# Second half of the sliding-window attention's output projection rewritten as a seven-product block multiplication, with its weight plan, activation factors and accumulation into x

A Trainium2 kernel in Tile, reviewed for correctness before it was run.

## The reference

~~~python
import math
import jax, jax.numpy as jnp
from jax import lax
import numpy as np
D_MODEL = 1024
BATCH = 1
SEQ = 512
DEPTH = 2
DEC_BATCH = 1
DEC_SEQ = 256
PAST_LEN = 128
N_MIXERS = 3
D_FF = 2816
NORM_EPS = 1e-6
HG_HEADS = 8
HG_KDIM = D_MODEL // HG_HEADS
HG_VDIM = D_MODEL // HG_HEADS
HG_CHUNK = 64
SW_HEADS = 16
SW_KV_HEADS = 4
SW_HEAD_DIM = D_MODEL // SW_HEADS
SW_WINDOW = 128
SW_BLOCK = 128
ROPE_THETA = 500000.0
ROPE_DIMS = SW_HEAD_DIM // 4
GRID_W = 64
NA_HEADS = 16
NA_HEAD_DIM = D_MODEL // NA_HEADS
NA_MAX_ROWS = 8
NA_COLS = 16
NA_QCOLS = 16
NA_KSPAN = NA_QCOLS + NA_COLS
N_LAYERS_A = len(range(0, DEPTH, N_MIXERS))
N_LAYERS_B = len(range(1, DEPTH, N_MIXERS))
N_LAYERS_C = len(range(2, DEPTH, N_MIXERS))
kernel_name = "hybrid_hgrn2_swa_natten_macaron_encoder"
F32 = jnp.float32
def rmsnorm(x, g):
    xf = x.astype(F32)
    y = xf * lax.rsqrt(jnp.mean(xf * xf, axis=-1, keepdims=True) + NORM_EPS)
    return (y * g.astype(F32)).astype(x.dtype)
def swiglu_ffn(x, w1, w2):
    gate, up = jnp.split(x @ w1, 2, axis=-1)
    return (jax.nn.silu(gate) * up) @ w2
def gla_chunk_scan(q, k, v, logf):
    B, T, H, K = q.shape
    V = v.shape[-1]
    C = HG_CHUNK
    N = T // C
    def to_chunks(a):
        return jnp.moveaxis(a.reshape(B, N, C, H, a.shape[-1]), 1, 0)
    qc, kc, vc, fc = to_chunks(q), to_chunks(k), to_chunks(v), to_chunks(logf)
    incl = jnp.asarray(np.tril(np.ones((C, C), dtype=bool)))
    def step(S, inp):
        qi, ki, vi, fi = inp
        qf, kf, vf = qi.astype(F32), ki.astype(F32), vi.astype(F32)
        b = jnp.cumsum(fi.astype(F32), axis=1)
        o_inter = jnp.einsum('bchk,bhkv->bchv', qf * jnp.exp(b), S)
        rel = b[:, :, None] - b[:, None, :]
        rel = jnp.where(incl[None, :, :, None, None], rel, -jnp.inf)
        A = jnp.einsum('bthk,btshk,bshk->bhts', qf, jnp.exp(rel), kf)
        o_intra = jnp.einsum('bhts,bshv->bthv', A, vf)
        b_end = b[:, -1]
        k_dec = kf * jnp.exp(b_end[:, None] - b)
        S_new = jnp.exp(b_end)[..., None] * S + jnp.einsum('bchk,bchv->bhkv', k_dec, vf)
        return S_new, (o_inter + o_intra).astype(v.dtype)
    S0 = jnp.zeros((B, H, K, V), F32)
    _, o = lax.scan(step, S0, (qc, kc, vc, fc))
    return jnp.moveaxis(o, 0, 1).reshape(B, T, H, V)
def hgrn2_mixer(x, w_in, w_o, g_norm, lb):
    B, T, _ = x.shape
    H, K, V = HG_HEADS, HG_KDIM, HG_VDIM
    q, i, g, f_fw, f_bw = jnp.split(x @ w_in, 5, axis=-1)
    q = q.reshape(B, T, H, K)
    i = i.reshape(B, T, H, V)
    def gates(fpre, lbd):
        lbd = lbd.astype(F32)
        f = lbd + (1.0 - lbd) * jax.nn.sigmoid(fpre.astype(F32))
        logf = jnp.log(f).reshape(B, T, H, K)
        k = (1.0 - f).reshape(B, T, H, K).astype(x.dtype)
        return k, logf
    k_f, logf_f = gates(f_fw, lb[0])
    k_b, logf_b = gates(f_bw, lb[1])
    o_fwd = gla_chunk_scan(q, k_f, i, logf_f)
    rev = lambda a: jnp.flip(a, axis=1)
    o_bwd = rev(gla_chunk_scan(rev(q), rev(k_b), rev(i), rev(logf_b)))
    o = (o_fwd + o_bwd).astype(F32)
    o = o * lax.rsqrt(jnp.mean(o * o, axis=-1, keepdims=True) + NORM_EPS)
    o = o * g_norm.astype(F32).reshape(H, V)
    o = o.reshape(B, T, H * V).astype(x.dtype) * jax.nn.silu(g)
    return o @ w_o
def rope_partial(x):
    T = x.shape[1]
    half = ROPE_DIMS // 2
    inv = jnp.exp(-jnp.arange(half, dtype=F32) * (2.0 / ROPE_DIMS) * math.log(ROPE_THETA))
    ang = jnp.arange(T, dtype=F32)[:, None] * inv[None, :]
    cos = jnp.cos(ang)[None, :, None, :]
    sin = jnp.sin(ang)[None, :, None, :]
    xr = x[..., :ROPE_DIMS].astype(F32)
    x1, x2 = xr[..., :half], xr[..., half:]
    rot = jnp.concatenate([x1 * cos - x2 * sin, x2 * cos + x1 * sin], axis=-1)
    return jnp.concatenate([rot.astype(x.dtype), x[..., ROPE_DIMS:]], axis=-1)
def window_gqa_mixer(x, w_qkv, w_o, sinks):
    B, T, _ = x.shape
    Hq, Hk, d = SW_HEADS, SW_KV_HEADS, SW_HEAD_DIM
    G = Hq // Hk
    L = SW_BLOCK
    nb = T // L
    q, k, v = jnp.split(x @ w_qkv, [Hq * d, Hq * d + Hk * d], axis=-1)
    q = rope_partial(q.reshape(B, T, Hq, d))
    k = rope_partial(k.reshape(B, T, Hk, d))
    v = v.reshape(B, T, Hk, d)
    pad = ((0, 0), (L, L), (0, 0), (0, 0))
    kb = jnp.pad(k, pad).reshape(B, nb + 2, L, Hk, d)
    vb = jnp.pad(v, pad).reshape(B, nb + 2, L, Hk, d)
    kband = jnp.concatenate([kb[:, :-2], kb[:, 1:-1], kb[:, 2:]], axis=2)
    vband = jnp.concatenate([vb[:, :-2], vb[:, 1:-1], vb[:, 2:]], axis=2)
    qb = q.reshape(B, nb, L, Hk, G, d)
    s = jnp.einsum('bnqhgd,bnkhd->bnhgqk', qb, kband).astype(F32) * (d ** -0.5)
    qpos = np.arange(nb)[:, None, None] * L + np.arange(L)[None, :, None]
    kpos = (np.arange(nb)[:, None, None] - 1) * L + np.arange(3 * L)[None, None, :]
    mask = (np.abs(kpos - qpos) <= SW_WINDOW) & (kpos >= 0) & (kpos < T)
    s = jnp.where(jnp.asarray(mask)[None, :, None, None], s, -jnp.inf)
    sink = sinks.astype(F32).reshape(Hk, G)[None, None, :, :, None, None]
    m = jnp.maximum(jnp.max(s, axis=-1, keepdims=True), sink)
    p = jnp.exp(s - m)
    denom = jnp.sum(p, axis=-1, keepdims=True) + jnp.exp(sink - m)
    o = jnp.einsum('bnhgqk,bnkhd->bnqhgd', (p / denom).astype(v.dtype), vband)
    return o.reshape(B, T, Hq * d) @ w_o
def neighbourhood_mixer(x, w_qkv, w_o, rpb):
    B, T, _ = x.shape
    H, d = NA_HEADS, NA_HEAD_DIM
    rows = T // GRID_W
    kr = min(NA_MAX_ROWS, rows)
    q, k, v = jnp.split(x @ w_qkv, 3, axis=-1)
    qg = q.reshape(B, rows, GRID_W, H, d)
    kg = k.reshape(B, rows, GRID_W, H, d)
    vg = v.reshape(B, rows, GRID_W, H, d)
    nqb = GRID_W // NA_QCOLS
    col_start = np.clip(np.arange(nqb) * NA_QCOLS - NA_COLS // 2, 0, GRID_W - NA_KSPAN)
    col_idx = col_start[:, None] + np.arange(NA_KSPAN)[None, :]
    qcol = np.arange(nqb)[:, None] * NA_QCOLS + np.arange(NA_QCOLS)[None, :]
    cs = np.clip(qcol - NA_COLS // 2, 0, GRID_W - NA_COLS)
    kcol = col_idx[:, None, :]
    col_valid = (kcol >= cs[..., None]) & (kcol < cs[..., None] + NA_COLS)
    dc = np.clip(kcol - qcol[..., None], -(NA_COLS - 1), NA_COLS - 1) + NA_COLS - 1
    bias_c = rpb.astype(F32)[:, :, dc]
    bias_c = jnp.where(jnp.asarray(col_valid)[None, None], bias_c, -jnp.inf)
    scale = d ** -0.5
    def row_block(r):
        rs = jnp.clip(r - kr // 2, 0, rows - kr)
        k_rows = lax.dynamic_slice_in_dim(kg, rs, kr, axis=1)
        v_rows = lax.dynamic_slice_in_dim(vg, rs, kr, axis=1)
        k_blk = k_rows[:, :, col_idx]
        v_blk = v_rows[:, :, col_idx]
        q_row = lax.dynamic_index_in_dim(qg, r, axis=1, keepdims=False)
        q_row = q_row.reshape(B, nqb, NA_QCOLS, H, d)
        s = jnp.einsum('bjqhd,bajchd->bhjqac', q_row, k_blk).astype(F32) * scale
        dr = rs + jnp.arange(kr) - r + NA_MAX_ROWS - 1
        bias = jnp.transpose(bias_c[:, dr], (0, 2, 3, 1, 4))
        s = s + bias[None]
        shp = s.shape
        p = jax.nn.softmax(s.reshape(shp[:4] + (kr * NA_KSPAN,)), axis=-1).reshape(shp)
        o = jnp.einsum('bhjqac,bajchd->bjqhd', p.astype(v.dtype), v_blk)
        return o.reshape(B, GRID_W, H * d)
    o = lax.map(row_block, jnp.arange(rows))
    o = jnp.moveaxis(o, 0, 1).reshape(B, T, H * d)
    return o @ w_o
def run_trunk(x, norm_g, final_norm_g, ffn_w1, ffn_w2, hg_w_in, hg_w_o, hg_g_norm, lb_all,
              sw_w_qkv, sw_w_o, sw_sinks, na_w_qkv, na_w_o, na_rpb):
    ia = ib = ic = 0
    for li in range(DEPTH):
        x = x + 0.5 * swiglu_ffn(rmsnorm(x, norm_g[li, 0]), ffn_w1[li, 0], ffn_w2[li, 0])
        h = rmsnorm(x, norm_g[li, 1])
        kind = li % N_MIXERS
        if kind == 0:
            mix = hgrn2_mixer(h, hg_w_in[ia], hg_w_o[ia], hg_g_norm[ia], lb_all[:, li])
            ia += 1
        elif kind == 1:
            mix = window_gqa_mixer(h, sw_w_qkv[ib], sw_w_o[ib], sw_sinks[ib])
            ib += 1
        else:
            mix = neighbourhood_mixer(h, na_w_qkv[ic], na_w_o[ic], na_rpb[ic])
            ic += 1
        x = x + mix
        x = x + 0.5 * swiglu_ffn(rmsnorm(x, norm_g[li, 2]), ffn_w1[li, 1], ffn_w2[li, 1])
    return rmsnorm(x, final_norm_g)
def setup_inputs(seed: int = 0) -> dict:
    key = jax.random.key(seed)
    ks = jax.random.split(key, 20)
    D = D_MODEL
    nrm = lambda k, shape, s: jax.random.normal(k, shape, F32) * s
    return {
        "x_prompt": nrm(ks[0], (BATCH, SEQ, D), 1.0),
        "x_sample": nrm(ks[1], (DEC_BATCH, DEC_SEQ, D), 1.0),
        "norm_g": 1.0 + nrm(ks[2], (DEPTH, 3, D), 0.02),
        "final_norm_g": 1.0 + nrm(ks[3], (D,), 0.02),
        "ffn_w1": nrm(ks[4], (DEPTH, 2, D, 2 * D_FF), D ** -0.5),
        "ffn_w2": nrm(ks[5], (DEPTH, 2, D_FF, D), D_FF ** -0.5),
        "hg_w_in": nrm(ks[6], (N_LAYERS_A, D, 5 * D), D ** -0.5),
        "hg_w_o": nrm(ks[7], (N_LAYERS_A, HG_HEADS * HG_VDIM, D), (HG_HEADS * HG_VDIM) ** -0.5),
        "hg_g_norm": 1.0 + nrm(ks[8], (N_LAYERS_A, HG_HEADS * HG_VDIM), 0.02),
        "hg_lb": nrm(ks[9], (2, DEPTH, HG_HEADS * HG_KDIM), 0.5),
        "sw_w_qkv": nrm(ks[10], (N_LAYERS_B, D, (SW_HEADS + 2 * SW_KV_HEADS) * SW_HEAD_DIM), D ** -0.5),
        "sw_w_o": nrm(ks[11], (N_LAYERS_B, SW_HEADS * SW_HEAD_DIM, D), (SW_HEADS * SW_HEAD_DIM) ** -0.5),
        "sw_sinks": nrm(ks[12], (N_LAYERS_B, SW_HEADS), 0.5),
        "na_w_qkv": nrm(ks[13], (N_LAYERS_C, D, 3 * NA_HEADS * NA_HEAD_DIM), D ** -0.5),
        "na_w_o": nrm(ks[14], (N_LAYERS_C, NA_HEADS * NA_HEAD_DIM, D), (NA_HEADS * NA_HEAD_DIM) ** -0.5),
        "na_rpb": nrm(ks[15], (N_LAYERS_C, NA_HEADS, 2 * NA_MAX_ROWS - 1, 2 * NA_COLS - 1), 0.1),
    }
def reference(x_prompt, x_sample, norm_g, final_norm_g, ffn_w1, ffn_w2, hg_w_in, hg_w_o,
              hg_g_norm, hg_lb, sw_w_qkv, sw_w_o, sw_sinks, na_w_qkv, na_w_o, na_rpb):
    lb_sm = jax.nn.softmax(hg_lb.astype(F32), axis=1)
    lb_all = jnp.cumsum(lb_sm, axis=1) - lb_sm[:, :1]
    y_prompt = run_trunk(x_prompt, norm_g, final_norm_g, ffn_w1, ffn_w2, hg_w_in, hg_w_o,
                         hg_g_norm, lb_all, sw_w_qkv, sw_w_o, sw_sinks, na_w_qkv, na_w_o, na_rpb)
    y_sample = run_trunk(x_sample, norm_g, final_norm_g, ffn_w1, ffn_w2, hg_w_in, hg_w_o,
                         hg_g_norm, lb_all, sw_w_qkv, sw_w_o, sw_sinks, na_w_qkv, na_w_o, na_rpb)
    return (y_prompt, y_sample)
_drawn_inputs = setup_inputs
def setup_inputs(seed=0):
    import zlib
    import numpy as np
    out = dict(_drawn_inputs(seed))
    spreads = {}
    factors = {'final_norm_g': 27.012,
     'hg_g_norm': 50.97,
     'sw_sinks': 200.0,
     'sw_w_qkv': 5.433,
     'sw_w_o': 5.441}
    for name, (base, spread) in spreads.items():
        noise = np.random.default_rng([zlib.crc32(name.encode()), seed]).standard_normal(out[name].shape)
        drawn = base * np.exp(spread * noise) if base else spread * noise
        out[name] = __import__('jax').numpy.asarray(drawn.astype(out[name].dtype))
    for name, factor in factors.items():
        out[name] = (out[name] * factor).astype(out[name].dtype)
    return out
~~~

## The kernel before

This version passed the check below.

Parts that the change does not touch are left out, as marked.

~~~python
import itertools
import math
from contextlib import ExitStack, nullcontext
import concourse.bass as bass
import concourse.tile as tile
from concourse import mybir
from concourse._compat import with_exitstack
F32 = mybir.dt.float32
F32R = mybir.dt.float32r
U8 = mybir.dt.uint8
AF = mybir.ActivationFunctionType
ALU = mybir.AluOpType
AX = mybir.AxisListType
P = 128
D = 1024
DFF = 2816
NC = D // P
NF = DFF // P
TA, TB = 512, 256
T = TA + TB
NBLK = T // P
EPS = 1e-6
HEADS = 8
LEVELS = 7
KV = 4
GQ = 4
HD = 64
RD = 16
NEG = -3.0e38
SEQS = ((0, TA), (TA, TB))
H = T // 2
HB = H // P
EARLY = (("f0", 0, 0), ("f0", 0, 1))
PLAIN = {"f0": 2, "f1": 1, "f2": 1, "f3": 1}
GATED = 2
GROUPS = (NF - 2) // 4
WBUFS = 8
RAWBUFS = 4
SLOTS = 21
RING = 1024
PACKED = 1
UP = ("p1", "p7", "p2", "p5", "p4", "p6", "p3")
OPEN = ("p1", "p2", "p7", "p3", "p6", "p5", "p4")
TOK = ("p1", "p2", "p7", "p6", "p5", "p4", "p3")
TCHAIN = {"p2": "p1", "p4": "p5", "p3": "p7"}
OUT = ("p1", "p2", "p3", "p7", "p6", "p4", "p5")
LEAD = ((0, 0), (0, 3), (0, 4), (1, 0))
DOWN = ("p1", "p2", "p5", "p4", "p7", "p6", "p3")
LAST = ("p1", "p2", "p6", "p7", "p4", "p5", "p3")
TAIL = (("b00", "b10"), ("t3", "t2"), ("t4", "t1"), ("b11",))
FACTOR = {"p1": "b00", "p2": "b10", "p3": "b11", "p4": "t4", "p5": "t1", "p6": "t2", "p7": "t3"}
UPF = {"p1": "b01", "p2": "b11", "p3": "b10", "p4": "s4", "p5": "s3", "p6": "s2", "p7": "s1"}
class Trunk:
    def __init__(self, ctx, tc, consts):
        self.tc, self.nc = tc, tc.nc
        pool = lambda name, **kw: ctx.enter_context(tc.tile_pool(name=name, bufs=1, **kw))
# ... lines 57 to 73 left out
    def ps(self, n=512):
        t = self.pp.tile([P, 512], F32, tag="ps", name=self.name("ps"), bufs=8)
        return t[:, :n]
    def tmp(self, n, dt=F32):
        tag, bufs, size = ("tA", 8, TA) if n > TB else ("tB", 2, TB)
        t = self.tp.tile([P, size], dt, tag=tag, name=self.name(tag), bufs=bufs)
        return t[:, :n]
    def big(self, shape, dt=F32):
        return self.ap.tile(shape, dt, tag="big", name=self.name("big"), bufs=SLOTS)
    def stat(self, n, bufs=16):
        t = self.sp.tile([P, 8], F32, tag="stat", name=self.name("stat"), bufs=bufs)
        return t[:, :n]
    def xt(self):
        return self.xp.tile([P, D], F32, tag="x", name=self.name("x"), bufs=NBLK)
    def pairs(self, tiles):
        return [[(t[:, 0, lo : lo + n], t[:, 1, lo : lo + n]) for t in tiles] for lo, n in SEQS]
    def setup(self, consts):
# ... lines 91 to 93 left out
        self.eps = cp.tile([P, 1], F32, name="eps")
# ... lines 95 to 103 left out
        self.identr = cp.tile([P, P], F32R, name="ident_r")
# ... lines 105 to 114 left out
        self.cols = cp.tile([P, n], F32, name="cols")
        nc.vector.tensor_copy(self.cols, pt)
    def load_tables(self):
        nc, cp = self.nc, self.cp
        sinks = self.consts[5]
        self.nsinks = cp.tile([P, KV * GQ], F32, name="nsinks")
        nc.scalar.dma_start(self.nsinks, sinks.partition_broadcast(P))
        nc.gpsimd.tensor_scalar(self.nsinks, self.nsinks, -1.0, 1.0, ALU.mult, ALU.mult)
    def load_masks(self):
        raw = self.big([P, LEVELS + 1, P])
        self.masks = self.tp.tile([P, LEVELS + 1, P], U8, tag="tB", name=self.name("masks"), bufs=2)
        self.nc.scalar.dma_start(raw, self.consts[1])
        self.nc.gpsimd.tensor_copy(self.masks, raw)
    def load_bands(self):
# ... lines 129 to 132 left out
        self.nc.scalar.dma_start(self.band, self.consts[3])
    def plan(self, key, src, shape):
        self.queue.append((key, (src,), shape, None))
    def plan_quad(self, key, srcs, shape, order, more=None):
        self.queue.append((key, srcs, shape, order))
        self.more[key] = more
    def into(self, out, src):
        self.nc.gpsimd.dma_start(out, src, accum_op=ALU.add)
    def load_next(self):
# ... lines 142 to 146 left out
        for i in (2, 3, 0, 1) if len(srcs) == 4 else range(len(srcs)):
            src = srcs[i]
            t = self.wp.tile([P, 1024], F32, tag="wr", name=self.name("wr"), bufs=RAWBUFS)
# ... lines 150 to 170 left out
    def wtile(self):
        return self.wp.tile([P, 1024], F32R, tag="w", name=self.name("w"), bufs=WBUFS)
# ... lines 173 to 182 left out
    def quad_steps(self, key, raws, srcs, order):
# ... lines 184 to 197 left out
        for i, src in enumerate(three):
            t = self.wp.tile([P, 512], F32, tag="s3", name=self.name("s3"), bufs=2)
# ... lines 200 to 204 left out
        if order == OPEN:
            self.into(s3[1], a21)
        def split(name, srcs, eng=None):
            if up:
                w = self.wtile()
# ... lines 210 to 239 left out
        return [(1 if up else 2, lambda name=name: step(name), gated(i)) for i, name in enumerate(order)]
    def tail_steps(self, key, srcs, order):
        nc = self.nc
        got = {}
# ... lines 244 to 262 left out
    def tok_steps(self, key, srcs, order):
        nc = self.nc
        flat = lambda t: t.rearrange("p a b -> p (a b)")
        def fetch(src):
            t = self.wp.tile([P, 1024], F32, tag="wr", name=self.name("wr"), bufs=RAWBUFS)
# ... lines 268 to 275 left out
        s3 = [
            [self.wp.tile([P, 512], F32, tag="s3", name=self.name("s3"), bufs=2) for _ in range(2)],
# ... lines 278 to 301 left out
    def stage_next(self):
# ... lines 303 to 311 left out
        while self.queue and sum(inuse(e) for e in self.loaded) + len(self.queue[0][1]) <= RAWBUFS:
            self.load_next()
    def take(self, key):
        while key not in self.staged:
            self.stage_next()
        return self.staged[key][:2]
    def release(self, key):
        self.held -= self.staged.pop(key)[2]
    def done(self, key):
        self.release(key)
        self.ahead()
# ... lines 323 to 330 left out
    def later(self, *steps):
        self.deferred += steps
    def run_later(self, n=1):
        for _ in range(min(n, len(self.deferred))):
            self.deferred.pop(0)()
    def mm3(self, out, a, b, first, last):
# ... lines 337 to 339 left out
        nc.tensor.matmul(out, a[1], b[0], start=False, stop=last)
    def split(self, src, hi, lo):
        self.last_hi = self.nc.scalar.copy(hi, src).ins
        self.last_lo = self.nc.vector.tensor_sub(lo, src, hi.bitcast(F32)).ins
    def load_x(self, srcs):
        nc = self.nc
        self.x = [None] * NBLK
# ... lines 347 to 393 left out
    def first_turns(self):
# ... lines 395 to 400 left out
        for m, pt in enumerate(pts):
# ... lines 402 to 410 left out
            if m == 3:
                with self.tc.issue_after(self.last_hi):
                    self.stage_next()
    def turn(self, half, part, row):
        nc = self.nc
        feeds_ffn = row != 4
# ... lines 417 to 435 left out
        if feeds_ffn:
            for kp in range(2):
                self.put(f"b{part}{half}", kp, self.tn[(part, half)][:, kp])
    def block(self, part, half, k):
        if (part, half) not in self.tn:
            self.tn[(part, half)] = self.big([P, 2, 2, H])
# ... lines 442 to 447 left out
    def operand(self, name, k, ops=None):
        t = (ops or self.ops)[(name, k // 2)]
        return t[:, k % 2, 0, :], t[:, k % 2, 1, :]
    def mix(self, b11, b12, b21, b22, put, early=False):
        sub = self.nc.vector.tensor_sub
        sub(b22, b12, b22)
# ... lines 454 to 467 left out
        put("t2", b11)
    def sums(self):
        tiles = lambda kp: [self.tn[(i // 2, i % 2)][:, kp] for i in range(4)]
        third = [tiles(kp)[3] for kp in range(2)]
# ... lines 472 to 510 left out
    def spill_factors(self):
        self.kept = {}
        for name in ("t3", "t2", "t1", "t4"):
            for kp in range(2):
                t = self.kept[(name, kp)] = self.dp.tile([P, 4 * H], F32, name=self.name("kept"))
# ... lines 516 to 520 left out
    xn = [None] * NBLK
    def after_block(self, b, row):
        if row is None:
            self.final_block(b)
# ... lines 525 to 553 left out
    def up_plain(self, tag, j, half, between, at):
# ... lines 555 to 567 left out
        return pss
    def gated(self, pss, act=None, dve=None):
        t = self.tmp(H)
        with self.tc.issue_after(act) if act else nullcontext():
# ... lines 572 to 686 left out
    def down_quad(self, tag, g, hid):
# ... lines 688 to 696 left out
        for name in DOWN:
# ... lines 698 to 719 left out
            self.done((tag, "down", g, name))
    def down_last(self, tag, hid, tail, next_row):
        nc = self.nc
        cols = lambda b, c: self.x[b][:, c * 512 : (c + 1) * 512]
# ... lines 724 to 765 left out
    def add_x(self, x, ps, c):
        if c == 1.0:
            self.nc.vector.tensor_add(x, ps, x)
        else:
            self.nc.vector.scalar_tensor_tensor(x, ps, c, x, ALU.mult, ALU.add)
    def ffn(self, tag, next_row):
        for g in range(GROUPS):
            hid = {}
# ... lines 774 to 819 left out
    def spill_x(self):
        self.spill = self.dp.tile([NBLK, P, D], F32, name=self.name("spill"))
# ... lines 822 to 869 left out
    @staticmethod
    def drain(it):
        for _ in it:
            pass
    def lower_bounds(self, row0):
        nc = self.nc
        a = self.cols[:, row0 : row0 + 32].rearrange("p (d l h) -> p d l h", d=2, l=2)
        buf = self.cp.tile([P, 6, 2, HEADS], F32, name="lb_buf")
# ... lines 878 to 949 left out
    def hgrn_gates(self, h, hd):
# ... lines 951 to 953 left out
        for d in range(2):
            fd, j = f[:, 1 - d, :], slice(h, h + 1)
            nc.vector.tensor_scalar(fd, fd, self.om_lb[:, d, j], self.lb[:, d, j], ALU.mult, ALU.add)
            nc.scalar.activation(k[:, d, :], fd, AF.Identity, bias=1.0, scale=-1.0)
            nc.vector.tensor_mul(q[:, 1 - d, :], qs, fd)
# ... lines 959 to 962 left out
    def scan_scores(self, pss, lhs, rhs):
        nc = self.nc
        for b in range(NBLK):
            s, i = (0, b) if b < 4 else (1, b - 4)
            nc.tensor.matmul(pss[s][:, i * P : (i + 1) * P], lhs(b), rhs(b), start=True, stop=True)
    def hgrn_scan(self, hd, v):
        nc = self.nc
# ... lines 970 to 974 left out
        def put(level, pss):
            for s, (off, n) in enumerate(SEQS):
                dst = A[:, off : off + n]
                if level == 0:
                    nc.vector.tensor_copy(dst, pss[s])
                    continue
                nb = n // P
                m = self.masks[:, level, :].unsqueeze(1).to_broadcast([P, nb, P])
                r = lambda t: t.rearrange("p (b j) -> p b j", b=nb)
                nc.vector.copy_predicated(r(dst), m, r(pss[s]))
        def picked(t, J):
            return bass.AP(t.tensor, t.offset, [list(t.ap[0]), [2 * J, T // (2 * J)], [T + J, 2], [1, J]])
        def packed(t, J):
            return t.rearrange("p (b g j) -> p b g j", g=2, j=J)
        tot, base = f, 0
        for l in range(LEVELS):
            c, J = T >> l, 1 << l
            nc.scalar.copy(packed(kop, J), picked(k, J))
            if J <= PACKED:
                qop = self.big([P, T])
                nc.scalar.copy(packed(qop, J), picked(q, J))
            def rhs(b):
                if J <= PACKED:
                    return blk(qop, b)
                return bass.AP(
                    q.tensor, q.offset + b * P, [list(q.ap[0]), [2 * J, P // (2 * J)], [T + J, 2], [1, J]]
                )
            pss = [self.ps(n) for _, n in SEQS]
            self.scan_scores(pss, lambda b: blk(kop, b), rhs)
            put(l, pss)
            if l == 0:
                pss = [self.ps(n) for _, n in SEQS]
                self.scan_scores(pss, lambda b: blk(kd, b), lambda b: blk(qs, b))
                put(LEVELS, pss)
            part = [list(q.ap[0])]
            both = bass.AP(q.tensor, q.offset, part + [[T + J, 2], [2 * J, c // 2], [1, J]])
            t = bass.AP(tot.tensor, tot.offset + base + 1, [list(tot.ap[0]), [T - 1, 2], [2, c // 2], [0, J]])
            nc.vector.tensor_mul(both, both, t)
            for d in range(2):
# ... lines 1014 to 1020 left out
            tot, base = totals, nbase
            yield
        F, Bk = 1, 0
        order = ((0, 0), (0, 1), (0, 2), (0, 4), (1, 1), (1, 2), (1, 3), (1, 5))
        kT = self.big([P, 12, P])
        S = self.big([P, 12, P])
        squares = kT[:, 8:, :], S[:, 8:10, :]
        for half in range(2):
            pt = self.ps()
            for i in range(4):
                d, b = order[half * 4 + i]
                nc.tensor.transpose(pt[:, i * P : (i + 1) * P], blk(k[:, d, :], b), self.ident)
            nc.scalar.copy(kT[:, half * 4 : half * 4 + 4, :], pt.rearrange("p (a b) -> p a b", a=4))
        vb = lambda b: v[b][:, h * P : (h + 1) * P]
        pds = []
        for half in range(2):
            pd = self.ps()
            for i in range(4):
                d, b = order[half * 4 + i]
                nc.tensor.matmul(pd[:, i * P : (i + 1) * P], kT[:, half * 4 + i, :], vb(b), start=True, stop=True)
            pds.append(pd)
        state = {}
        for d, steps in ((0, ((0, None), (1, 0), (2, 1), (4, None))), (1, ((3, None), (2, 3), (1, 2), (5, None)))):
            for b, prev in steps:
                i = order.index((d, b))
                ds = pds[d][:, (i % 4) * P : (i % 4 + 1) * P]
                if prev is None:
                    nc.scalar.copy(S[:, i, :], ds)
                else:
                    dec = totals[:, 1 - d, base + b : base + b + 1]
                    nc.vector.scalar_tensor_tensor(S[:, i, :], S[:, order.index((d, prev)), :], dec, ds, ALU.mult, ALU.add)
                state[(d, b)] = S[:, i, :]
        yield
        pos = [self.ps(n) for _, n in SEQS]
        for b in range(NBLK):
            s, i = (0, b) if b < 4 else (1, b - 4)
            o = pos[s][:, i * P : (i + 1) * P]
            terms = [(blk(A, b), vb(b))]
            if (0, b - 1) in state and b != 4:
                terms.append((blk(q[:, F, :], b), state[(0, b - 1)]))
            if (1, b + 1) in state and b != 3:
                terms.append((blk(q[:, Bk, :], b), state[(1, b + 1)]))
            for j, (l_, r_) in enumerate(terms):
                nc.tensor.matmul(o, l_, r_, start=(j == 0), stop=(j == len(terms) - 1))
        for s, (off, n) in enumerate(SEQS):
            nb = n // P
            sq = squares[s]
            nc.scalar.square(sq, pos[s].rearrange("p (b j) -> p b j", b=nb))
            for b in range(nb):
                nc.scalar.copy(vb(off // P + b), pos[s][:, b * P : (b + 1) * P])
            nc.vector.tensor_reduce(
                self.hss[:, h, off // P : off // P + nb], sq, AX.X, ALU.add
            )
    def plan_hgrn(self, w_in, w_o):
        def chunk(h, c):
            lo = c * D + h * P
            self.plan(("hgrn", h, c), w_in[:, lo : lo + P], (NC, P))
        for h, c in LEAD:
            chunk(h, c)
        def quad(key, w, order):
            rows = w.rearrange("(k m a p) c -> k m p a c", k=2, m=2, p=P)
            srcs = [[rows[k][m][:, :, c * 512 : (c + 1) * 512] for m in range(2)] for c in range(2) for k in range(2)]
            self.plan_quad(key, srcs, None, order)
        quad(("v",), w_in[:, D : 2 * D], TOK)
        for h in range(1, HEADS):
            for c in (0, 3, 4):
                if (h, c) not in LEAD:
                    chunk(h, c)
        quad(("g",), w_in[:, 2 * D : 3 * D], TOK)
        quad(("o",), w_o, OUT)
    def plan_out(self, tag, w_o):
        for half in range(2):
            for c in range(2):
                for i in range(2):
                    lo = half * 512 + i * 256
                    self.plan((tag, half, c, i), w_o[lo : lo + 256, c * 512 : (c + 1) * 512], (2, 512))
    def plan_swa(self, w_qkv, w_o):
        for tag, c in (("kv", D), ("q0", 0), ("q1", 512)):
            self.plan_tok(tag, w_qkv, c)
        self.plan_out("sw_o", w_o)
    def hgrn(self, lb_row, gn_row, next_row):
        nc = self.nc
        with self.tc.issue_after(self.last_act), self.tc.issue_after(self.last_dve):
            self.lower_bounds(lb_row)
        self.later(self.spill_x)
        self.hss = self.cp.tile([P, HEADS, NBLK], F32, name="hss")
        heads = [{} for _ in range(HEADS)]
        for half in range(2):
            for n, (h, c) in enumerate(LEAD):
                for i, _ in enumerate(self.hgrn_chunk(h, heads[h], c, (half,))):
                    if half == 0 and n and i != 1:
                        self.run_later()
            self.run_later(len(self.deferred))
        vs = {}
        def vtile(b):
            if b not in vs:
                vs[b] = self.xt()
            return vs[b]
        cols = lambda b, c: vtile(b)[:, c * 512 : (c + 1) * 512]
        def evac_v(name, i, ps):
            x11, x12, x21, x22 = cols(i, 0), cols(HB + i, 0), cols(i, 1), cols(HB + i, 1)
            if name == "p1":
                nc.scalar.activation(x22, ps, AF.Copy, scale=-1.0)
            elif name == "p2":
                nc.scalar.copy(x11, ps)
            elif name == "p4":
                nc.vector.tensor_add(x21, ps, x22)
            elif name == "p3":
                nc.vector.tensor_sub(x12, ps, x22)
            elif name == "p5":
                nc.vector.tensor_sub(x22, x22, ps)
            else:
                nc.vector.tensor_add(x22, ps, x22)
        self.spill_factors()
        for at in self.tok_quad(("v",), TOK, TCHAIN, self.ops, evac_v):
            if at == ("p6", HB - 1, 1):
                self.load_masks()
                self.hgrn_gates(0, heads[0])
        scan = lambda hd: self.hgrn_scan(hd, vs)
        def stream():
            for h in range(1, HEADS):
                for c in (0, 3, 4):
                    if (h, c) not in LEAD:
                        yield from self.hgrn_chunk(h, heads[h], c, range(2))
                self.hgrn_gates(h, heads[h])
        rs = self.cp.tile([P, HEADS, NBLK], F32, name="hrs")
# ... lines 1147 to 1152 left out
        def evac_g(name, i, ps):
            if name == "p1":
                if i == 0:
                    gq["x22"] = wide()
                nc.scalar.activation(gq["x22"][:, i], ps, AF.Copy, scale=-1.0)
                return
            if name == "p2":
                if i == 0:
                    gq["x11"] = wide()
                nc.scalar.activation(gq["x11"][:, i], ps, AF.Silu)
                return
            x22 = gq["x22"][:, i]
            if name == "p5":
                nc.vector.tensor_sub(x22, x22, ps)
                if i == 0:
                    gq["s22"] = wide()
                nc.scalar.activation(gq["s22"][:, i], x22, AF.Silu)
                gated(1, 1, i)
            elif name in ("p4", "p3"):
                q = "x21" if name == "p4" else "x12"
                if i == 0:
                    gq[q] = wide()
                t = gq[q][:, i]
                if name == "p4":
                    nc.vector.tensor_add(t, ps, x22)
                else:
                    nc.vector.tensor_sub(t, ps, x22)
                nc.scalar.activation(t, t, AF.Silu)
                gated(int(name == "p3"), int(name == "p4"), i)
            else:
                nc.vector.tensor_add(x22, ps, x22)
        def gated(half, part, i):
            b = half * HB + i
            sg = gq["s22" if half and part else f"x{part + 1}{half + 1}"][:, i]
            u = vs[b][:, part * 512 : (part + 1) * 512]
            nc.vector.tensor_mul(u, u, sg)
        def scaled(first, last):
# ... lines 1190 to 1193 left out
        uops, un = {}, {}
        def turned(half, part):
            t = un[(part, half)] = self.big([P, 2, 2, H])
            for j in range(4):
                h = 4 * part + j
                pt = self.ps(H)
                for i in range(HB):
                    src = vs[half * HB + i][:, h * P : (h + 1) * P]
                    nc.tensor.transpose(pt[:, i * P : (i + 1) * P], src, self.ident)
                gn = self.cols[:, gn_row + h : gn_row + h + 1]
                nc.scalar.activation(t[:, j // 2, j % 2, :], pt, AF.Copy, scale=gn)
            if (part, half) != (0, 1):
                for kp in range(2):
                    self.put(f"b{part}{half}", kp, t[:, kp], uops)
        def mixed(kp):
            tiles = (un[(i // 2, i % 2)][:, kp] for i in range(4))
            self.mix(*tiles, lambda name, src: self.put(name, kp, src, uops), True)
        def gate():
            need = {"p1": "t3", "p2": "t2", "p7": "t1", "p6": "t4"}
            for at in self.tok_quad(("g",), TOK, TCHAIN, self.ops, evac_g):
                if at[1:] == (HB - 1, 1) and at[0] in need:
                    self.reload_factor(need[at[0]])
                yield at
        feed = itertools.chain(stream(), gate())
        for h in range(HEADS - 1):
            early = (lambda i, h=h: i in (1, 4) and len(ready) and scaled(*ready.pop(0))) if h > 3 else None
            self.weave(scan(heads[h]), feed, 16 if h == 0 else 18, also=early)
            if h == 3:
                rstds(0, 4)
# ... lines 1223 to 1229 left out
        for at in feed:
            if at == ("p5", 1, 0):
                turned(0, 0)
            elif at == ("p4", 1, 1):
                turned(1, 1)
            elif at == ("p3", 1, 0):
                turned(0, 1)
                self.reload_x(range(HB))
        oq = {}
        xc = lambda b, c: self.x[b][:, c * 512 : (c + 1) * 512]
        def seed_o(name, i, ps):
            src = {"p6": "first", "p4": "sum", "p5": "sum"}.get(name)
            if src:
                nc.scalar.activation(ps, oq[src][:, i], AF.Copy, scale=-1.0 if name == "p5" else 1.0)
        def evac_o(name, i, ps):
            if name == "p1":
                if i == 0:
                    oq["first"] = wide()
                nc.scalar.activation(oq["first"][:, i], ps, AF.Copy, scale=-1.0)
            elif name == "p3":
                if i == 0:
                    oq["third"], oq["sum"] = wide(), wide()
                nc.scalar.copy(oq["third"][:, i], ps)
            elif name == "p7":
                nc.vector.tensor_sub(oq["sum"][:, i], ps, oq["third"][:, i])
                nc.vector.tensor_add(xc(HB + i, 0), ps, xc(HB + i, 0))
            elif name == "p6":
                nc.vector.tensor_add(oq["sum"][:, i], ps, oq["sum"][:, i])
            elif name == "p2":
                nc.vector.tensor_add(xc(i, 0), ps, xc(i, 0))
            elif name == "p4":
                nc.vector.tensor_add(xc(i, 1), ps, xc(i, 1))
                self.after_block(i, next_row)
                if i == HB - 1:
                    self.run_later()
            else:
                b = HB + i
                nc.vector.tensor_sub(xc(b, 1), xc(b, 1), ps)
                nc.vector.tensor_add(xc(b, 0), ps, xc(b, 0))
                self.after_block(b, next_row)
                if b == HB:
                    self.run_later()
        chains = {"p2": "p1", "p6": "p1", "p5": "p1", "p7": "p3", "p4": "p3"}
        for name, i, end in self.tok_quad(("o",), OUT, chains, uops, evac_o, seed_o):
            if (name, i, end) == ("p1", 1, 0):
                turned(1, 0)
                self.reload_x(range(HB, NBLK))
            elif (name, i, end) in (("p2", 0, 0), ("p2", 1, 1)):
                mixed(int(i))
    def rotate(self, ps, heads, pos, t):
        nc = self.nc
        v = lambda t: t.rearrange("p (h d) -> p h d", d=HD)
        x, tv = v(ps), v(t)
        nc.scalar.copy(tv[:, :, RD:], x[:, :, RD:])
        c, sn = (self.rope[:, pos, i, :].unsqueeze(1) for i in range(2))
        h2 = RD // 2
        nc.vector.tensor_mul(tv[:, :, :RD], x[:, :, :RD], c.to_broadcast([P, heads, RD]))
        rv = self.tmp(heads * RD).rearrange("p (h d) -> p h d", d=RD)
        nc.vector.tensor_mul(rv[:, :, :h2], x[:, :, h2:RD], sn[:, :, :h2].to_broadcast([P, heads, h2]))
        nc.vector.tensor_mul(rv[:, :, h2:], x[:, :, :h2], sn[:, :, h2:].to_broadcast([P, heads, h2]))
        nc.vector.tensor_add(tv[:, :, :RD], tv[:, :, :RD], rv)
    def transpose_r(self, dst, src):
        self.nc.tensor.transpose(dst.bitcast(F32R), src, self.identr)
    def swa(self, next_row):
        nc = self.nc
        self.load_bands()
        self.later(self.spill_x)
        kT = [self.big([P, 2, T], F32R) for _ in range(KV)]
        vv = [self.big([P, 3, KV, P], F32R) for _ in range(2)]
        def put_kv(s, b, ps):
            off, n = SEQS[s]
            gb = off // P + b
            st = self.big([P, KV, 2, P], F32R)
            kh, kl = st[:, :, 0, :], st[:, :, 1, :]
            k = self.tmp(256)
            self.rotate(ps[:, :256], KV, b, k)
            self.split(k.rearrange("p (h d) -> p h d", d=HD), kh[:, :, :HD], kl[:, :, :HD])
            nc.scalar.copy(kh[:, :, HD:], kh[:, :, :HD].bitcast(F32))
            nc.scalar.copy(kl[:, :, HD:], kl[:, :, :HD].bitcast(F32))
            src = ps[:, 256:].rearrange("p (g d) -> p g d", d=HD)
            v = vv[gb // 3][:, gb % 3]
            nc.scalar.copy(v[:, :, :HD], src)
            nc.vector.tensor_sub(v[:, :, HD:], src, v[:, :, :HD].bitcast(F32))
            def rest():
                for g in range(KV):
                    pt = self.ps(256)
                    for i in range(2):
                        self.transpose_r(pt[:, i * P : (i + 1) * P], st[:, g, i, :])
                    nc.scalar.copy(kT[g][:, :, gb * P : (gb + 1) * P], pt.rearrange("p (a b) -> p a b", a=2))
            return rest
        self.drain(self.proj_tok("kv", put_kv))
        qtok = {}
        def put_q(half):
            def f(s, b, ps):
                gb = SEQS[s][0] // P + b
                if half and gb % 3 == 0:
                    hold.append(self.big([P, 3, 512]))
                t = hold[gb // 3][:, gb % 3] if half else self.xt()[:, :512]
                self.rotate(ps, 512 // HD, b, t)
                for gg in range(2):
                    qtok[(s, b, half * 2 + gg)] = t[:, gg * 256 : (gg + 1) * 256]
            hold = []
            return f
        tiles = [None] * NC
        of = {}
        def units(gs):
            def alloc(g):
                if g not in of:
                    of[g] = self.big([P, 2, T])
                return of[g]
            for g in gs:
                for s, (off, n) in enumerate(SEQS):
                    for b in range(n // P):
                        q = lambda s=s, b=b, g=g: qtok[(s, b, g)]
                        yield Unit(self, s, b, g, q, kT, vv, lambda g=g: alloc(g))
        def split_out(g, i, s):
            off, n = SEQS[s]
            if s == 0:
                tiles[2 * g + i] = self.big([P, 2, T], F32R)
            hi, lo = (tiles[2 * g + i][:, half, off : off + n] for half in range(2))
            self.split(of[g][:, i, off : off + n], hi, lo)
        q = itertools.chain(self.proj_tok("q0", put_q(0)), self.proj_tok("q1", put_q(1)))
        wo = self.out_proj("sw_o", 0, tiles, None)
        for _ in range(8):
            next(q)
        piece = lambda g: lambda: next(g, None)
        extra = [(i * 5 / 4 - 4, piece(q)) for i in range(16)]
        extra += [(18 + 2 * i, piece(q)) for i in range(25)]
        extra.append((46, self.reload_x))
        for n in range(12):
            extra.append(((50, 58, 83)[n // 4] + 2 * (n % 4), lambda n=n: split_out(n // 4, n // 2 % 2, n % 2)))
        extra += [(66 + i * 3 / 2, piece(wo)) for i in range(24)]
        self.pipeline(list(units(range(KV))), extra)
        for n in range(4):
            split_out(3, n // 2, n % 2)
        self.drain(wo)
        self.drain(self.out_proj("sw_o", 1, tiles, next_row))
    def out_proj(self, tag, half, act, next_row):
        for c in range(2):
            for b in range(NBLK):
                ps = self.ps()
                sl = slice(b * P, (b + 1) * P)
                for i in range(4):
                    key = (tag, half, c, i // 2)
                    wh, wl = self.take(key)
                    t = act[half * 4 + i]
                    self.mm3(ps, (t[:, 0, sl], t[:, 1, sl]), (wh[:, i % 2, :], wl[:, i % 2, :]), i == 0, i == 3)
                    if i == 1:
                        if b == NBLK - 1:
                            self.done(key)
                        yield
                self.add_x(self.x[b][:, c * 512 : (c + 1) * 512], ps, 1.0)
                if b == NBLK - 1:
                    self.done(key)
                if half and c:
                    self.after_block(b, next_row)
                    if b in (HB - 1, HB):
                        self.run_later()
                elif not half and b % 2:
                    self.run_later()
                yield
    def final_block(self, b):
        nc = self.nc
        outs = self.out_args[1]
        s, row = (0, b * P) if b * P < TA else (1, b * P - TA)
        out = outs[s][row : row + P, :]
        halves = [slice(lo, lo + 512) for lo in (0, 512)]
        if b < HB:
            y, r = self.big([P, D]), self.stat(1)
            nc.scalar.activation(y, self.x[b], AF.Square, accum_out=r)
            nc.scalar.activation(r, r, AF.Sqrt, bias=self.eps, scale=1.0 / D)
            nc.vector.reciprocal(r, r)
            nc.vector.scalar_tensor_tensor(y, self.x[b], r, self.g_final, ALU.mult, ALU.mult)
            nc.sync.dma_start(out, y)
            return
        y, bias = self.final[b]
        r = self.stat(1)
        lo, hi = halves
        nc.scalar.activation(y[:, lo], self.x[b][:, lo], AF.Square, accum_out=r)
        nc.scalar.activation(r, r, AF.Sqrt, bias=bias, scale=1.0 / D)
        nc.vector.reciprocal(r, r)
        if b < NBLK - 1:
            nc.vector.scalar_tensor_tensor(y, self.x[b], r, self.g_final, ALU.mult, ALU.mult)
            nc.sync.dma_start(out, y)
            return
        x, y, g, out = (t.rearrange("p (a c) -> p a c", a=2) for t in (self.x[b], y, self.g_final, out))
        for sl in (slice(0, 256), slice(256, 512)):
            nc.scalar.activation(y[:, 1, sl], y[:, 1, sl], AF.Copy, scale=r)
            nc.vector.scalar_tensor_tensor(y[:, 0, sl], x[:, 0, sl], r, g[:, 0, sl], ALU.mult, ALU.mult)
            nc.sync.dma_start(out[:, :, sl], y[:, :, sl])
    def final_part(self, b):
        nc = self.nc
        y, r = self.big([P, D]), self.stat(1)
        hi = slice(512, D)
        nc.scalar.activation(y[:, hi], self.x[b][:, hi], AF.Square, accum_out=r)
        nc.scalar.activation(r, r, AF.Identity, bias=self.eps, scale=1.0 / D)
        if b == NBLK - 1:
            nc.vector.tensor_mul(y[:, hi], self.x[b][:, hi], self.g_final[:, hi])
        self.final[b] = y, r
    def load_final(self):
        self.final = {}
        self.g_final = self.big([P, D])
        with self.tc.issue_after(self.last_load.ins):
            self.nc.sync.dma_start(self.g_final, self.out_args[0].partition_broadcast(P))
    def pipeline(self, units, extra):
        events = []
        def at(step, rank, *calls):
            events.append((step, rank, len(events), calls))
        for i, u in enumerate(units):
            t = 4 * i
            u.moved = i < 21
# ... lines 1441 to 1451 left out
            at(t + 8 + u.nkb, 4, u.finish)
        for step, call in extra:
            at(step, 3, call)
        for _, _, _, calls in sorted(events, key=lambda e: e[:3]):
            for c in calls:
                c()
class Unit:
    def __init__(self, k, s, b, g, q, kT, vv, of):
        self.k, self.s, self.b, self.g, self.q = k, s, b, g, q
        self.kT, self.vv, self.of = kT[g], vv, of
        self.off, n = SEQS[s]
        nb = n // P
# ... lines 1464 to 1466 left out
        self.band = k.band[:, (self.k0 - b + 1) * P : (self.k1 - b + 1) * P]
        self.keys = slice(self.off + self.k0 * P, self.off + self.k1 * P)
        self.split = {}
    def query(self):
        k = self.k
        q = self.q().rearrange("p (h d) -> p h d", d=HD)
        st = k.wp.tile([P, 512], F32R, tag="s3", name=k.name("s3"), bufs=2)
        self.st = st.rearrange("p (h d) -> p h d", d=P)
        k.split(q, self.st[:, :, :HD], self.st[:, :, HD:])
    def turn(self):
        k, nc = self.k, self.k.nc
# ... lines 1478 to 1480 left out
        self.qT = k.tmp(512, F32R)
        nc.scalar.copy(self.qT, pt)
    def scores(self, i):
        k, nc = self.k, self.k.nc
# ... lines 1485 to 1488 left out
        qi = self.qT[:, i * P : (i + 1) * P]
        nc.tensor.matmul(ps, qi, self.kT[:, 0, self.keys], start=True, stop=False)
        nc.tensor.matmul(ps, qi, self.kT[:, 1, self.keys], start=False, stop=True)
        h = self.g * GQ + i
        nc.vector.tensor_tensor_reduce(
# ... lines 1494 to 1497 left out
            k.nsinks[:, h : h + 1],
            ALU.add,
            ALU.min,
            self.nm[:, i : i + 1],
# ... lines 1502 to 1620 left out
_INS = [
# ... lines 1622 to 1635 left out
_OUTS = [((1, TA, D), "float32"), ((1, TB, D), "float32")]
def kernel(**inputs):
# ... lines 1638 to 1646 left out
    for name, a in given.items():
        arrays[f"in_{name}_dram"] = a
        args.append(nc.dram_tensor(f"in_{name}_dram", a.shape, _mybir.dt.from_np(a.dtype), kind="ExternalInput").ap())
    for i, (shape, dtype) in enumerate(_OUTS):
        dt = _mybir.dt.from_np(_np.dtype(dtype))
        args.append(nc.dram_tensor(f"out_{i}_dram", shape, dt, kind="ExternalOutput").ap())
# ... lines 1653 to 1658 left out
~~~

## The change

The last 512 contraction rows of `sw_w_o` are multiplied with seven block products instead of eight, using the weight staging that the FFN down projection already has (`plan_quad` with order `LAST`). The activation factors are built in place from `of[2]` and `of[3]`, partly during the attention pipeline and partly through hooks between products. The first 512 rows keep the plain projection, interleaved with attention as before. Sums that serve two output blocks are added to the residual once by VectorE and once by an accumulating DMA, so the PE does less work.

~~~diff
--- before.py
+++ after.py
@@ -1087,18 +1087,17 @@
                 if (h, c) not in LEAD:
                     chunk(h, c)
         quad(("g",), w_in[:, 2 * D : 3 * D], TOK)
         quad(("o",), w_o, OUT)
-    def plan_out(self, tag, w_o):
-        for half in range(2):
-            for c in range(2):
-                for i in range(2):
-                    lo = half * 512 + i * 256
-                    self.plan((tag, half, c, i), w_o[lo : lo + 256, c * 512 : (c + 1) * 512], (2, 512))
     def plan_swa(self, w_qkv, w_o):
         for tag, c in (("kv", D), ("q0", 0), ("q1", 512)):
             self.plan_tok(tag, w_qkv, c)
-        self.plan_out("sw_o", w_o)
+        for c in range(2):
+            for i in range(2):
+                self.plan(("sw_o", 0, c, i), w_o[i * 256 : (i + 1) * 256, c * 512 : (c + 1) * 512], (2, 512))
+        rows = w_o[512:, :].rearrange("(h k p) c -> h p k c", p=P, k=2)
+        srcs = [rows[h][:, :, c * 512 : (c + 1) * 512] for c in range(2) for h in range(2)]
+        self.plan_quad(("sw_o", 1), srcs, (2, 512), LAST)
     def hgrn(self, lb_row, gn_row, next_row):
         nc = self.nc
         with self.tc.issue_after(self.last_act), self.tc.issue_after(self.last_dve):
             self.lower_bounds(lb_row)
@@ -1329,10 +1328,10 @@
                 for gg in range(2):
                     qtok[(s, b, half * 2 + gg)] = t[:, gg * 256 : (gg + 1) * 256]
             hold = []
             return f
-        tiles = [None] * NC
-        of = {}
+        tiles = [None] * (NC // 2)
+        of, facs = {}, {}
         def units(gs):
             def alloc(g):
                 if g not in of:
                     of[g] = self.big([P, 2, T])
@@ -1347,46 +1346,113 @@
             if s == 0:
                 tiles[2 * g + i] = self.big([P, 2, T], F32R)
             hi, lo = (tiles[2 * g + i][:, half, off : off + n] for half in range(2))
             self.split(of[g][:, i, off : off + n], hi, lo)
+        whole, early, late = slice(0, H), slice(0, 2 * P), slice(2 * P, H)
+        part = lambda g, half, at=whole: of[g][:, :, half * H + at.start : half * H + at.stop]
+        def factor(name, src, at=whole):
+            if name not in facs:
+                facs[name] = self.big([P, 2, 2, H], F32R)
+            self.split(src, *(facs[name][:, :, i, at] for i in range(2)))
+        def lead():
+            nc.vector.tensor_sub(part(2, 0), part(2, 0), part(2, 1))
+        def mixed(at):
+            add, sub = nc.vector.tensor_add, nc.vector.tensor_sub
+            b11 = part(3, 1, at)
+            for name, op, out, x, y in (
+                ("t2", add, part(2, 0, at), part(2, 0, at), b11),
+                ("t3", sub, part(2, 1, at), part(2, 1, at), b11),
+                ("t4", sub, part(3, 0, at), part(3, 0, at), part(2, 0, at)),
+            ):
+                op(out, x, y)
+                factor(name, out, at)
         q = itertools.chain(self.proj_tok("q0", put_q(0)), self.proj_tok("q1", put_q(1)))
-        wo = self.out_proj("sw_o", 0, tiles, None)
+        wo = self.out_proj("sw_o", tiles)
         for _ in range(8):
             next(q)
         piece = lambda g: lambda: next(g, None)
         extra = [(i * 5 / 4 - 4, piece(q)) for i in range(16)]
         extra += [(18 + 2 * i, piece(q)) for i in range(25)]
         extra.append((46, self.reload_x))
-        for n in range(12):
-            extra.append(((50, 58, 83)[n // 4] + 2 * (n % 4), lambda n=n: split_out(n // 4, n // 2 % 2, n % 2)))
+        for n in range(8):
+            extra.append(((50, 58)[n // 4] + 2 * (n % 4), lambda n=n: split_out(n // 4, n // 2 % 2, n % 2)))
+        extra += [(83, lambda: factor("b00", part(2, 0))), (86, lead)]
         extra += [(66 + i * 3 / 2, piece(wo)) for i in range(24)]
         self.pipeline(list(units(range(KV))), extra)
-        for n in range(4):
-            split_out(3, n // 2, n % 2)
+        factor("b10", part(3, 0))
         self.drain(wo)
-        self.drain(self.out_proj("sw_o", 1, tiles, next_row))
-    def out_proj(self, tag, half, act, next_row):
+        hooks = {
+            ("p1", 0): lambda: (factor("t1", part(2, 0)), mixed(early)),
+            ("p1", HB - 1): lambda: mixed(late),
+            ("p6", 0): lambda: factor("b11", part(3, 1)),
+        }
+        for at in self.out_quad("sw_o", facs, next_row):
+            hooks.pop(at, lambda: None)()
+    def out_quad(self, tag, facs, next_row):
+        nc = self.nc
+        cols = lambda b, c: self.x[b][:, c * 512 : (c + 1) * 512]
+        banks, sums = {}, {}
+        for name in LAST:
+            wh, wl = self.take((tag, 1, name))
+            chain = {"p2": "p1", "p3": "p5"}.get(name, name)
+            h = facs[FACTOR[name]]
+            if name in ("p1", "p7"):
+                sums[name] = self.big([P, HB, 512])
+            for i in range(HB):
+                if name == chain:
+                    banks[(chain, i)] = self.ps()
+                ps = banks[(chain, i)]
+                sl = slice(i * P, (i + 1) * P)
+                for kp in range(2):
+                    a, w = (h[:, kp, 0, sl], h[:, kp, 1, sl]), (wh[:, kp, :], wl[:, kp, :])
+                    for q, (x, y) in enumerate(((0, 0), (0, 1), (1, 0))):
+                        nc.tensor.matmul(
+                            ps,
+                            a[x],
+                            w[y],
+                            start=name == chain and kp == 0 and q == 0,
+                            stop=kp == 1 and q == 2,
+                            skip_group_check=True,
+                        )
+                x11, x12, x21, x22 = cols(i, 0), cols(HB + i, 0), cols(i, 1), cols(HB + i, 1)
+                if name == "p1":
+                    nc.scalar.copy(sums["p1"][:, i], ps)
+                elif name == "p6":
+                    nc.vector.tensor_sub(sums["p1"][:, i], sums["p1"][:, i], ps)
+                    self.into(x12, sums["p1"][:, i])
+                elif name == "p7":
+                    nc.vector.tensor_sub(sums["p7"][:, i], ps, sums["p1"][:, i])
+                    nc.vector.tensor_add(x21, x21, sums["p7"][:, i])
+                    self.into(x22, sums["p7"][:, i])
+                elif name == "p5":
+                    nc.vector.tensor_sub(x22, x22, ps)
+                else:
+                    dst = {"p2": x11, "p4": x21, "p3": x12}[name]
+                    nc.vector.tensor_add(dst, ps, dst)
+                if name in ("p4", "p3"):
+                    self.after_block(i if name == "p4" else HB + i, next_row)
+                if (name, i) in (("p5", HB - 1), ("p3", 0)):
+                    self.run_later()
+                yield name, i
+            self.done((tag, 1, name))
+    def out_proj(self, tag, act):
         for c in range(2):
             for b in range(NBLK):
                 ps = self.ps()
                 sl = slice(b * P, (b + 1) * P)
                 for i in range(4):
-                    key = (tag, half, c, i // 2)
+                    key = (tag, 0, c, i // 2)
                     wh, wl = self.take(key)
-                    t = act[half * 4 + i]
+                    t = act[i]
                     self.mm3(ps, (t[:, 0, sl], t[:, 1, sl]), (wh[:, i % 2, :], wl[:, i % 2, :]), i == 0, i == 3)
                     if i == 1:
                         if b == NBLK - 1:
                             self.done(key)
                         yield
                 self.add_x(self.x[b][:, c * 512 : (c + 1) * 512], ps, 1.0)
                 if b == NBLK - 1:
                     self.done(key)
-                if half and c:
-                    self.after_block(b, next_row)
-                    if b in (HB - 1, HB):
-                        self.run_later()
-                elif not half and b % 2:
+                if b % 2:
                     self.run_later()
                 yield
     def final_block(self, b):
         nc = self.nc
~~~

## The check

The check is the build for the chip, then a run in the instruction-level simulator with its race detector on. The run must end, and the outputs must be finite and agree with the reference within bounds. The ways it can end:

A. it passes
B. a data race: two accesses to the same memory (SBUF, PSUM or DRAM) that nothing orders, a PSUM bank conflict among them
C. a semaphore race: a wait that different increments can meet, or an increment or clear that is not ordered with a wait and can change what the wait sees
D. deadlock or hang: instructions wait on each other for ever, whether the build finds the cycle, the simulator stops, or the run times out
E. NaN or inf turns up in an output or on the way
F. wrong values: finite, but they differ from the reference by more than the check allows
G. a read of memory that was never written or still holds another tile's data, or an access out of bounds
H. the build refuses the kernel: no space, an operand or instruction that the hardware rules do not allow, or a check of the builder such as low-precision accumulation
I. the chip stops the program with an error

## The review, before the run

**Algebra.** Write B11, B12, B21, B22 for `part(2,0)`, `part(2,1)`, `part(3,0)`, `part(3,1)`.
- `lead` leaves B11−B12 (t1). `mixed` gives t2 = B11−B12+B22, t3 = B12−B22 and t4 = B21−t2.
- Take the weight factors as plain sums: s1 = A21+A22, s2 = s1+A11, s3 = A11+A21, s4 = s2+A12. The add-only `into` suggests this.
- The outputs are then C11 = p1+p2, C12 = p1−p6+p5+p3, C21 = p7−(p1−p6)+p4 and C22 = p7−(p1−p6)−p5.
- The evacuations in `out_quad` do exactly that, including p3 chained on p5 after p5 has been subtracted from `x22`.

**Layout.** `"(h k p) c -> h p k c"` gives row 512+256h+128k+p, which matches `of[2+h][:, k]`. The source order, c then h, matches the other quads.

**In-place factors.** t1 is split before `mixed(early)` overwrites `part(2, 0)`. b00 (step 83) precedes `lead` (86), and b10 is split before t4 overwrites `part(3, 0)`. b11 is never overwritten. Unit 17, the last of g = 2, finishes near 68+8+2 = 78. Safe.

**PSUM.** p1/p2 and p5/p3 each hold three banks, and at most three more are open at once, out of eight. Only the chain's first matmul has `start`, so the written bits survive the mid-chain read. Safe.

**x and sums.** The accumulating DMAs into `x12` and `x22` are on tracked tiles. The later VectorE access to the same slice waits for them. `after_block` follows the last update of each block.

**"big" slots.** The old peak was about 4+2+2+4+8 = 20. The new one holds four `tiles` plus the first factor, which is lower. Safe.

**Weight staging during attention: least trust.** The tag `"s3"` has `bufs=2`. `quad_steps` fills both slots for a quad in its own body (`for i, src in enumerate(three)`). `Unit.query` takes its `st` from the same tag. Previously only single-source chunks were loaded from the start of the attention pipeline to its last query, so the two users did not meet.

Now the quad follows directly after the four half-0 chunks. `stage_next` loads it when `sum(inuse) + 4 <= RAWBUFS`, that is, when all four half-0 raws have been staged.
- q1's chunks are released around steps 58 to 64, so the load should come near step 64 to 66.
- At the latest, `wo` call 13 (step 66+19.5 = 85.5) forces it by taking `("sw_o", 0, 1, 1)`.
- Unit 17 (t = 68) needs q1's 24th piece at step 64, so queries run no earlier than about t−4. Unit 23 (t = 92) therefore queries at 88 or later.
- At least one query, and probably those of units 18 to 23, comes after the quad's two s3 tiles in code order.

Such a query needs the quad's s3 released, which needs the p7 weights split.
- `WBUFS` is 8 and each down-type product takes two tiles. Half 0's c = 1 chunks hold four, and p1 and p2 take the other four.
- p6 and p7 must wait for the `done` calls at `wo` calls 22 and 23 (steps 99 and 100.5).
- Those matmuls write `"ps"` tiles that come later in code order than unit 23's score tiles, and first writes of one tag keep code order.
- Unit 23's scores need its query.

The cycle is: query → s3 slot → p7 split → w slots → last `wo` matmuls → ps order → scores → query. If s3 is loaded only when p1 is staged (step 81), the cycle still closes. A first `s3` write inside the p7 step would avoid it, but the visible loop does not look like that. Nothing in the change moves the query to another tag or delays the quad's load.

**Residual doubts.** The staging code for `LAST` with `more=None` is not shown. A refusal or a wrong sign there is possible but less likely.

A 0.20, B 0.02, C 0.01, D 0.66, E 0.01, F 0.04, G 0.02, H 0.04, I 0.00

Forecast: D

## The result

The version deadlocked.

~~~text
DeadlockException: Deadlock detected!
Tile w_3144_20676 (needed by I-20678, InstTensorCopy from kernel.py::216) is waiting for a slot of tag 'w' of pool 'wp' (bufs=8); all of that tag's slots are held by w_3002_20101, w_3003_20102, w_3021_20160, w_3022_20161, w_3030_20207, w_3031_20208, w_3048_20267, w_3049_20268.
Tile wr_3234_21068 (needed by I-21069, InstDMACopy from kernel.py::155) is waiting for a slot of tag 'wr' of pool 'wp' (bufs=4); all of that tag's slots are held by wr_3050_20271, wr_3051_20273, wr_3052_20275, wr_3053_20277.
Tile s3_3063_20316 (needed by I-20317, InstTensorCopy from kernel.py::342) is waiting for a slot of tag 's3' of pool 'wp' (bufs=2); all of that tag's slots are held by s3_3054_20280, s3_3055_20283.
If the tiles on a line above must be live at the same time, raise bufs= for their tag or give some of them another tag.
  line 1719, in kernel: with _tile.TileContext(nc) as tc:
~~~

## The repair

A later version passed the same check. Against the failing version:

~~~diff
--- before.py
+++ after.py
@@ -189,20 +189,21 @@
             part = lambda i, k: srcs[i].rearrange("(k p) c -> p k c", p=P)[:, k : k + 4, :]
             three = [part(1, 0)] + ([part(0, 4)] if order == OPEN else [])
         else:
             a11, a12, a21, a22 = (flat(t) for t in raws)
             three = [srcs[2][:, i : i + 1, :] for i in range(2)]
         spare = up and (PLAIN[key[0]] == 2 or key[1] > 3)
         if not up:
             self.into(a21, a22)
         s3 = []
+        more = self.big([P, 2, 512]) if key[0] == "sw_o" else None
         for i, src in enumerate(three):
-            t = self.wp.tile([P, 512], F32, tag="s3", name=self.name("s3"), bufs=2)
+            t = more[:, i] if more else self.wp.tile([P, 512], F32, tag="s3", name=self.name("s3"), bufs=2)
             self.last_load = nc.sync.dma_start(t.rearrange("p (a b) -> p a b", a=src.shape[1]), src)
             self.into(t, a11 if up else a11[:, i * 512 : (i + 1) * 512])
             s3.append(t)
         if up:
             self.into(a21, a22)
         if order == OPEN:
             self.into(s3[1], a21)
         def split(name, srcs, eng=None):
             if up:
~~~

## Why

**Lines that cause it.** `plan_swa` now queues `self.plan_quad(("sw_o", 1), srcs, (2, 512), LAST)` directly behind the four half-0 chunks of `sw_o`. For this quad, `quad_steps` takes two tiles with `tag="s3"`, `bufs=2`, in `for i, src in enumerate(three):`. `Unit.query` takes its `st` from the same tag. Before the change nothing in the `sw_o` plan used `s3`, so the attention queries did not meet a quad's tiles there.

**Order in the code, by the numbers in the tile names.**
1. The weight pairs 3002/3003, 3021/3022, 3030/3031 and 3048/3049 come first and fill `WBUFS = 8`. They are very probably the four half-0 chunks: those are queued just before the quad, and the quad loads only when all four raw slots are free.
2. Next come `wr_3050` to `wr_3053`, which fill the four raw slots, and at once `s3_3054` and `s3_3055`, which fill the two `s3` slots. These are the quad's.
3. Eight names after `s3_3055` comes `s3_3063`, needed at `kernel.py::342`. Counted from the listing, line 342 is the `scalar.copy` in `Trunk.split`, and `Unit.query` calls that on an `s3` tile.
4. Later come `w_3144`, needed at line 216 inside `quad_steps`, and `wr_3234`, needed by a load at line 155.

**The cycle.**
- The query is later in the code than the quad's two `s3` tiles and waits for one of them.
- Those are freed when the quad's splits have read them. The quad's first wanted weight tile is `w_3144`, since all eight holders are older, and it finds no slot.
- The half-0 pairs are freed by `out_proj`'s matmuls. A c = 0 pair has its last reader at b = 5, calls 11 and 12 of `wo` counted from 1 (the review counts from 0), steps 81 and 82.5.
- Those matmuls write `ps` tiles. If they follow the blocked unit's `ps` tiles in the code, they cannot be written first, because tiles of one tag are first written in code order. The unit's `ps` tiles need its query, which closes the circle.

The `ps` link is inferred: the message lists only slot shortages, and `ps` had none. The `wr` line is a consequence, since the raws are held until the quad's splits have read them.

**The repair.** It adds `more = self.big([P, 2, 512]) if key[0] == "sw_o" else None` and `t = more[:, i] if more else ...`. Only this quad's two tiles leave `s3`, for halves of one `big` tile. The query then finds a free `s3` slot and its unit proceeds. The `out_proj` matmuls follow, half-0 pairs come free, and the quad can be split. Both changed lines are needed and nothing else changed.

This cures the cycle and does not silence a check. The version passed with `WBUFS`, `RAWBUFS` and the `s3` count untouched, so the `w` and `wr` shortages were waits that end once `s3` is no longer part of the circle. The algebra, the hooks and the in-place factors have nothing to do with it.

**Not settled.** Which unit's query blocked, and which product last reads the `s3` tiles, since those lines are left out. Raising `bufs` for `s3` instead is not run.

## On a chip

Scheduling stopped while the kernel was being built, so no program existed to run on a chip. Were the same circular waits emitted, the engines would hang: the Trainium skill's page "Debugging Trainium Hangs" names an unsatisfiable set of dependencies as a cause of kernel hangs.

## The review in hindsight

The review forecast D and named the right pair: the quad's two `s3` tiles against a later `Unit.query` with `bufs=2`. The deciding step was "`Unit.query` takes its `st` from the same tag", joined with the load condition on `RAWBUFS` that puts the quad's load before the last queries. The tile numbers confirm that the `s3` tiles follow the raws immediately.

One link of the cycle was placed too late. The review wrote "Half 0's c = 1 chunks hold four, and p1 and p2 take the other four", and so let the block start at p6 and p7 and close through the last `wo` calls. The message shows all eight `w` slots held by tiles older than the quad, with the quad's first weight tile already waiting.

The assumption was that the c = 0 matmuls had run. By its own estimate the quad loads near steps 64 to 66, while the last reader of the c = 0 chunks sits at steps 81 and 82.5. A query placed between them can block those matmuls by the same `ps` argument it used for c = 1. Whether the quad starves at p1 or at p6, its `s3` tiles stay held and the query waits, so the forecast did not depend on this.

## What to carry to other kernels

When weights move to another staging routine, list every tag that routine takes and every other user of those tags that is live over the same stretch of code. Place the holders of all of that tag's slots and the waiter in code order, then follow what frees each holder: if for every one of them that needs work later in the code than the waiter, and that work's tile comes behind the waiter or a tile that depends on it on any tag, the slots deadlock. In a message with several starved tags, the one to change may be a single shared tag; here moving two tiles out of `s3` was enough, and the `w` and `wr` counts stayed as they were.
